# A change to a kernel

A Trainium2 kernel in Tile. Each change is traced through the code before it is run; then its result is given, and at the end why.

## The inputs

From the reference program:

~~~python
D_MODEL = 1024
BATCH = 1
SEQ = 512
DEPTH = 1
HEAD_DIM = 64
N_ATTN_HEADS = 8
N_HGRN_HEADS = 8
ATTN_WIDTH = N_ATTN_HEADS * HEAD_DIM
HGRN_WIDTH = N_HGRN_HEADS * HEAD_DIM
MIX_WIDTH = ATTN_WIDTH + HGRN_WIDTH
IN_PROJ_WIDTH = 3 * ATTN_WIDTH + 4 * HGRN_WIDTH
DILATED_CONFIGS = ((128, 1), (512, 4), (2048, 16))
ATTN_BLOCK = 128
HGRN_CHUNK = 32
N_GROUPS = 4
EXPERTS_PER_GROUP = 8
N_EXPERTS = N_GROUPS * EXPERTS_PER_GROUP
EXPERT_TOP_K = 2
D_EXPERT = 512
MOE_BLOCK = 128
EPS = 1e-6
DEPTH_2 = 2
GRID_W = 64
CTX_LEN = 256
N_EVEN = (DEPTH_2 + 1) // 2
N_ODD = DEPTH_2 // 2
D_FF = 4 * D_MODEL
N_MOD = 6
F32 = jnp.float32
MLA_HEADS = 8
MLA_NOPE = 64
MLA_ROPE = 32
MLA_V = 64
MLA_QK = MLA_NOPE + MLA_ROPE
MLA_Q_RANK = 3 * D_MODEL // 8
MLA_KV_RANK = D_MODEL // 4
ROPE_THETA = 10000.0
Q_BLOCK = 128
GLA_HEADS = 4
GLA_DK = 64
GLA_DV = 128
GLA_GATE_RANK = 16
GLA_GATE_NORM = 16.0
GLA_CHUNK = 64
GDN_HEADS = 8
GDN_DK = 64
GDN_DV = 128
GDN_CONV = 3
GDN_CHUNK = 64
def setup_inputs(seed=0):
    out = dict(first_inputs(seed))
    for name, value in second_inputs(seed + 1).items():
        if name != "x":
            out[name + "_2"] = value
    return out
def setup_inputs(seed=0):
    import zlib
    import numpy as np
    out = dict(_drawn_inputs(seed))
    spreads = {}
    factors = {'b_group': 4.838,
     'b_router': 4.939,
     'norm1_w_2': 2.678,
     'mla_q_norm_2': 8.0,
     'mla_w_uq_2': 3.189,
     'mla_kv_norm_2': 8.0,
     'gla_gate_bias_2': 8.0,
     'gla_o_norm_2': 7.632,
     'gdn_o_norm_2': 27.261,
     'norm2_w_2': 5.972}
    for name, (base, spread) in spreads.items():
        noise = np.random.default_rng([zlib.crc32(name.encode()), seed]).standard_normal(out[name].shape)
        drawn = base * np.exp(spread * noise) if base else spread * noise
        out[name] = jnp.asarray(drawn.astype(out[name].dtype))
    for name, factor in factors.items():
        out[name] = (out[name] * factor).astype(out[name].dtype)
    return out
~~~

## The kernel

This version passes the check below. Parts that the changes do not touch are left out, as marked.

~~~python
import math
from contextlib import ExitStack, contextmanager
import numpy as np
import concourse.bass as bass
import concourse.tile as tile
from concourse import mybir
F32 = mybir.dt.float32
F32R = mybir.dt.float32r
I32 = mybir.dt.int32
U32 = mybir.dt.uint32
AF = mybir.ActivationFunctionType
ALU = mybir.AluOpType
PSUM = bass.MemoryType.PSUM
AX = mybir.AxisListType
P = 128
# ... lines 16 to 57 left out
def consts_b2():
# ... lines 59 to 62 left out
    row, col = np.floor(t / 64), t % 64
# ... lines 64 to 77 left out
    same = p // 64 == f // 64
# ... lines 79 to 107 left out
class Ref:
# ... lines 109 to 115 left out
    def rearrange(self, *a, **k):
        return self._do("rearrange", a, k)
# ... lines 118 to 122 left out
    def shape(self):
# ... lines 124 to 129 left out
    def region(self):
        row = self.base.row
        p0, f0 = divmod(self.d.offset, row)
        p1, f1 = p0, f0
        for st, n in self.d.ap:
# ... lines 135 to 142 left out
    def __init__(self, make, row, tag=None, bufs=0, psum=False, dram=False, name=""):
        self._make, self.row, self.tag, self.bufs, self.psum, self.dram, self.name = make, row, tag, bufs, psum, dram, name
# ... lines 145 to 158 left out
        self.next = {}
    def tile(self, shape, dtype, name=None, tag=None, bufs=1, padded_shape=None):
        row = int(np.prod(shape[1:]))
        key = (tuple(shape), dtype)
        d = self.rec.dummies.get(key)
        if d is None:
            d = self.rec.dummies[key] = self.rec.dummy.dram_tensor(f"d{len(self.rec.dummies)}", tuple(shape), dtype, kind="Internal").ap()
        if tag is None:
            return Ref(Base(lambda _: self.pool.tile(list(shape), dtype, name=name, bufs=bufs), row, psum=self.psum, name=name), d)
        k = dict(padded_shape=padded_shape) if padded_shape is not None else {}
        def make(slot):
            if slot is None:
                slot = self.next[tag] = (self.next.get(tag, -1) + 1) % bufs
            return self.pool.tile(list(shape), dtype, name=name, tag=f"{tag}{slot}", bufs=1, **k)
        return Ref(Base(make, row, (id(self.pool), tag), bufs, self.psum, name=name), d)
# ... lines 174 to 184 left out
class Rec:
# ... lines 186 to 209 left out
    def call(self, eng, method, a, k):
# ... lines 211 to 229 left out
        mode = None
        if eng == "tensor":
            mode = tuple(32 if v <= 32 else 64 if v <= 64 else 128 for v in (a[1].shape[0], int(np.prod(a[1].shape[1:]))))
        elif eng == "gpsimd" and method != "memset" or eng == "vector" and sum(not r.base.psum for r in reads) > 1:
            mode = "port"
        if eng == "tensor":
            m, n = (int(np.prod(r.shape[1:])) for r in a[1:3])
            extra = c * (0.6 if method == "matmul" and m <= 64 and a[1].shape[0] <= 64 else 1.0)
            if method == "matmul":
                rows = n * (4 if a[1].d.dtype == F32 else 1) / 2.4 * a[1].shape[0] * min(m, 128) / 16384
# ... lines 240 to 242 left out
        if eng == "tensor" and u is not None and u.eng == "tensor" and u.key is out.base and u.cost < (600 if self.fine else 3000) and u.mode == mode:
            u.calls.append((eng, method, a, k))
# ... lines 245 to 247 left out
        else:
# ... lines 249 to 253 left out
            self.units.append(u)
# ... lines 255 to 263 left out
    def cost(self, eng, method, a, k, out, reads):
        n = int(np.prod(out.shape[1:])) if len(out.shape) > 1 else 1
        if eng == "tensor":
            if method == "transpose":
                return 55.0 + 0.43 * max(n, out.shape[0]), LAT
            kk, m = a[1].shape[0], int(np.prod(a[1].shape[1:]))
            n = int(np.prod(a[2].shape[1:]))
# ... lines 271 to 276 left out
        if method in ("dma_start", "indirect_dma_start"):
            size = min(int(np.prod(v.shape)) for v in [out] + reads[:1])
# ... lines 279 to 284 left out
        n = max([n] + [int(np.prod(r.shape[1:])) for r in reads])
# ... lines 286 to 305 left out
    def edges(self):
# ... lines 307 to 309 left out
        for u in self.units:
            u.need = [v.idx for b in u.need or () for v, _, w in b.acc if w]
            for ref, w in u.uses:
                b = ref.base
                if b.first is None:
# ... lines 315 to 317 left out
                    bases.append(b)
# ... lines 319 to 323 left out
                for v, r, vw in b.acc:
# ... lines 325 to 327 left out
                    if not (w and v is not u and reg[0] <= r[0] and r[1] <= reg[1] and reg[2] <= r[2] and r[3] <= reg[3]):
                        keep.append((v, r, vw))
                b.acc = keep
                b.acc.append((u, reg, w))
        for u in self.units:
# ... lines 333 to 336 left out
            for v, lat in u.pred.items():
                self.units[v].succ.append((u.idx, lat))
# ... lines 339 to 350 left out
    def defer(self):
# ... lines 352 to 361 left out
        for i in sorted(lazy):
# ... lines 363 to 366 left out
            while todo and not u.need:
                for s, _ in U[todo.pop()].succ:
                    if s not in seen:
                        seen.add(s)
                        if s in lazy:
                            todo.append(s)
# ... lines 373 to 376 left out
            for p in u.need or list(U[user].pred):
# ... lines 378 to 383 left out
                if v is not None and v < i and v not in u.pred:
                    u.pred[v] = 0.0
                    U[v].succ.append((i, 0.0))
    def schedule(self):
# ... lines 388 to 393 left out
        for u in U:
            u.part = (u.ph or "").split(".")[0]
            members.setdefault(u.part, []).append(u.idx)
        for b in bases:
# ... lines 398 to 400 left out
            for k, n, part in [(b.tag, b.bufs, None)] + [(k, self.caps[k], b.cap[0].split(".")[0]) for k in b.cap if k in self.caps]:
                g = groups.setdefault(k, (n, np.zeros(N + 1, np.int32), part))
                g[1][b.first:b.last + 1] += 1
                b.groups.append(g)
# ... lines 405 to 419 left out
        mode = None
# ... lines 421 to 428 left out
        def tiles(u):
            at, new = 0.0, []
            for b in u.uses.values():
                if b.live:
                    at = max(at, b.start)
                else:
                    new.append(b)
            for n, b in enumerate(new):
# ... lines 437 to 445 left out
        while len(order) < N:
            best = None
            for e in self.ENG:
# ... lines 449 to 453 left out
                while c:
# ... lines 455 to 463 left out
                    put.append((p, i))
# ... lines 465 to 495 left out
            if e == "tensor":
# ... lines 497 to 499 left out
                for g, x in enumerate(clock):
# ... lines 501 to 504 left out
                for g, x in enumerate(clock):
# ... lines 506 to 512 left out
            order.append(i)
# ... lines 514 to 571 left out
class Stream:
    def __init__(self, b, T, parts=8):
        self.b, self.T, self.sb, self.parts = b, T, b.sb, parts
        self.nc, self.c, self.I = b.nc, b.c, b.I
        self.flip, self.fresh = 0, False
        self.halves = [slice(0, T)]
    def t(self, w=None, dt=F32, name="t"):
        return self.sb.tile([P, w or self.T], dt, name=self.b.nm(name), tag="t", bufs=self.b.nt, padded_shape=[P, 512])
    def small(self, shape, dt=F32, name="s"):
        n = int(np.prod(shape[1:]))
        t = self.sb.tile([shape[0], n], dt, name=self.b.nm(name), tag="s", bufs=32, padded_shape=[P, 32])
        return t if len(shape) == 2 else t.rearrange("p (a b) -> p a b", b=shape[2])
    def blk(self, n, dt=F32, name="k", w=None):
        w = w or self.T
        per, r = 512 // w, []
# ... lines 587 to 590 left out
    def pq(self):
        return self.b.pq()
    def copy(self, out, p):
        self.flip ^= 1
        (self.nc.scalar.copy if self.flip else self.nc.vector.tensor_copy)(out, p)
    def wunit(self, ap, need, cols):
        nc, r = self.nc, []
        for o in range(0, ap.shape[1], 512):
            w = min(512, ap.shape[1] - o)
# ... lines 600 to 604 left out
            nc.scalar.copy(wh, raw)
# ... lines 606 to 613 left out
    def gemmT(self, units, xs, evict, k0=0, cols=256, halves=0):
# ... lines 615 to 617 left out
        def unit(W, ws, sl, u):
# ... lines 619 to 625 left out
            n = W.shape[0]
            nk = W.shape[2] // cols
            for j in range(n):
                if len(ws) == j:
                    ws.append(self.wunit(W[j], xh, cols))
# ... lines 631 to 647 left out
        for u in range(halves, len(units)):
            nc.fine = fresh and u == 0
            unit(units[u], ws[u], slice(0, self.T), u)
        nc.fine = False
    def project(self, units, xs, evict, first=0):
        if len(self.halves) == 1:
            return self.gemmT(units, xs, evict)
        for i, k in enumerate((first, 1 - first)):
            self.gemmT([W[k:k + 1] for W in units], xs, evict, k0=4 * k, halves=i * len(units))
    def gemmN(self, units, xs, evict):
        xh, xl = xs
        NB = self.T // P
        fresh, self.fresh = self.fresh, False
        for u, W in enumerate(units):
# ... lines 662 to 664 left out
            n = W.shape[0]
            nk = W.shape[2] // 256
# ... lines 667 to 677 left out
    def rstds(self, groups, n, heads=1):
        nc, c, T = self.nc, self.c, self.T
        ones = c["blk64"] if heads == 2 else c["ones"]
        def squares(g, sl):
# ... lines 682 to 684 left out
            for k, x in enumerate(tiles):
                q = qs[k]
                nc.scalar.activation(q, x[:, sl], AF.Square, scale=float(n) ** -0.5)
                if k == len(tiles) - 1 and k > 6:
                    add.append(q)
# ... lines 690 to 698 left out
        if len(groups) > 1:
            made = [squares(g, slice(0, T)) for g in range(len(groups))]
        def spread(g, sl=slice(0, T)):
# ... lines 702 to 704 left out
            for i, a in enumerate(sums):
# ... lines 706 to 722 left out
    def split(self, h, l, v):
        self.nc.scalar.copy(h, v)
        self.nc.vector.tensor_sub(l, v, h)
    def split_all(self, v):
        xs = self.blk(len(v), F32R, "xh"), self.blk(len(v), F32R, "xl")
        for k, a in enumerate(v):
            self.split(xs[0][k], xs[1][k], a)
        return xs
    def norm(self, x, gain, shift=None, halves=False):
# ... lines 732 to 734 left out
        for sl in self.halves if halves else [slice(0, self.T)]:
# ... lines 736 to 746 left out
class B:
    def __init__(self, tc, I, O):
        self.tc, self.nc, self.I, self.O = tc, Rec(tc), I, O
        self.es = ExitStack()
        self.n = 0
    def nm(self, s):
        self.n += 1
        return f"{s}{self.n}"
    def start(self):
        nc, tc = self.nc, self.tc
        e = self.es.enter_context
# ... lines 758 to 764 left out
    def pq(self):
        return self.ps.tile([P, 512], F32, name=self.nm("pq"), tag="pq", bufs=8)
    def consts(self, pool, g):
        t = pool.tile(list(PACKED[g][0].shape), F32, name="const_" + g)
# ... lines 769 to 771 left out
    def x_tiles(self, name, pool=None, T=512, load=None):
        r = []
        for j in range(2):
            t = (pool or self.cp).tile([P, 4, T], F32, name=self.nm(name), tag=f"x{T}{j}", bufs=1)
# ... lines 776 to 779 left out
    def mixer1(self, s, out):
        nc, tc, I, c = self.nc, self.tc, self.I, self.c
# ... lines 782 to 799 left out
        s.gemmT([W[u] for u in range(6, 12)], xs, lambda m, p: (
            nc.vector.tensor_scalar(hT[m], p, -80.0, None, op0=ALU.max) if 4 <= m < 8 else s.copy(hT[m], p)))
        s.gemmN([W[12], W[13]], xs, lambda u, t, p: s.copy(iN[t][:, u * 256:(u + 1) * 256], p))
# ... lines 803 to 807 left out
        s.gemmT([W[u] for u in range(0, 4)], xs, lambda m, p: s.copy(qkT[m], p))
        s.gemmN([W[4], W[5]], xs, lambda u, t, p: s.copy(vN[t][:, u * 256:(u + 1) * 256], p))
# ... lines 810 to 814 left out
        s.project([I["w_out"][u] for u in range(4)], mh, lambda m, p, sl=slice(None): nc.vector.tensor_add(x[m][:, sl], x[m][:, sl], p), 1)
        out += x
    def attn1(self, s, qkT, vN, ga, mix):
        nc, tc, c = self.nc, self.tc, self.c
        ao = s.blk(4, name="ao")
        for hp in range(4):
# ... lines 821 to 825 left out
            for i in range(4):
                n = (i + 1) * P
                prs, pTs = [], []
                for a in range(2):
# ... lines 830 to 845 left out
                    nc.scalar.copy(pT[:, :n], t[:, :n])
                    pTs.append(pT)
# ... lines 848 to 852 left out
            nc.scalar.copy(ao[hp], po)
# ... lines 854 to 857 left out
    def hgrn(self, s, hT, iN, lb, oml, gain, mix):
# ... lines 859 to 861 left out
        for i in range(2):
            a = s.t(name="hA")
            nc.gpsimd.memset(a, 0.0)
            Am.append(a.rearrange("p (b j) -> p b j", b=4))
        mask = c["causT32"].bitcast(U32)[:, None, :].to_broadcast([P, 4, P])
        for p in range(4):
# ... lines 868 to 892 left out
            for bk in range(4):
# ... lines 894 to 897 left out
                vm.append(v)
# ... lines 899 to 902 left out
            nc.scalar.copy(kN, kps)
# ... lines 904 to 937 left out
            nc.scalar.copy(o, po)
# ... lines 939 to 942 left out
def moe(b, s, x, fill):
    nc, tc, c, I = b.nc, b.tc, b.c, b.I
    T = 512
    V = nc.vector
# ... lines 947 to 973 left out
    def R(*shape, keep=False):
        n = int(np.prod(shape))
        if keep:
            a = b.cp.tile([P, n], F32, name=b.nm("rk"))
# ... lines 978 to 982 left out
        if len(shape) == 1:
            return a
        names = "abcd"[:len(shape)]
        return a.rearrange(f"p ({' '.join(names)}) -> p {' '.join(names)}", **dict(zip(names, shape)))
    bc = lambda a, shape: a.to_broadcast([P] + list(shape))
    L = R(4, 36)
    V.tensor_copy(L, pt[:, :144].rearrange("p (t e) -> p t e", t=4))
    for t in range(4):
        for j in range(2):
# ... lines 992 to 995 left out
            s.copy(hr, p)
# ... lines 997 to 1029 left out
    V.tensor_scalar(g1, e2, 1.0, None, op0=ALU.add)
# ... lines 1031 to 1037 left out
    A = R(4, 32)
    V.tensor_add(A, E[0], E[1])
    pr = s.pq()
    for t in range(4):
        nc.tensor.matmul(pr[:, t * 32:(t + 1) * 32], c["upper"], A[:, t], start=True, stop=t == 0)
        for u in range(t):
            nc.tensor.matmul(pr[:, t * 32:(t + 1) * 32], c["ones"], A[:, u], start=False, stop=u == t - 1)
    for t in range(4):
        nc.tensor.matmul(pr[:, 128:160], c["ones"], A[:, t], start=t == 0, stop=t == 3)
# ... lines 1047 to 1049 left out
    nb, st, inc = R(32), R(32), R(32)
# ... lines 1051 to 1053 left out
    one = R(32)
# ... lines 1055 to 1087 left out
        V.tensor_scalar(ps_, q, 64.0, 64.0, op0=ALU.mult, op1=ALU.add)
# ... lines 1089 to 1091 left out
        V.tensor_scalar(ov, rk, 64.0, None, op0=ALU.is_ge)
        V.scalar_tensor_tensor(bl, bl, 1.0, q, op0=ALU.add, op1=ALU.add)
# ... lines 1094 to 1098 left out
        row = c["row1" if i == 0 else "row2"][:, :, None]
# ... lines 1100 to 1124 left out
    def expert(nq, xix, yix, wsel):
        n = nq * 64
        m4 = lambda name, tag: b.sb.tile([P, 1024], F32, name=b.nm(name), tag=tag, bufs=2)
# ... lines 1128 to 1132 left out
        for j in range(2):
# ... lines 1134 to 1137 left out
            s.copy(xT[j], p[:, :4 * n].rearrange("p (k t) -> p k t", k=4))
        gu = [s.pq(), s.pq()]
        for w, W in enumerate((WG, WU)):
# ... lines 1141 to 1153 left out
        nc.scalar.copy(hT[:, :4 * n], p[:, :4 * n])
# ... lines 1155 to 1163 left out
        for m in range(2):
            s.copy(ys[:n, m * 512:(m + 1) * 512], y[m][:n])
# ... lines 1166 to 1184 left out
def combine(b, s, x, yd, g1, g2):
    nc, c = b.nc, b.c
    V = nc.vector
    z = []
    for t in range(4):
        for m in range(2):
# ... lines 1191 to 1195 left out
            z.append(y[0])
# ... lines 1197 to 1201 left out
class Block2:
    def __init__(self, b):
        self.b, self.nc, self.tc, self.c, self.I, self.cp = b, b.nc, b.tc, b.c, b.I, b.cp
# ... lines 1205 to 1210 left out
    def ada(self, s, l):
# ... lines 1212 to 1224 left out
        for g in range(3):
# ... lines 1226 to 1233 left out
            nc.scalar.copy(r, pp)
# ... lines 1235 to 1242 left out
        for i, nm in enumerate(("norm1", "norm2")):
            w = self.v[nm][:, 8 * l:8 * l + 8][:, :, None].to_broadcast([P, 8, 2])
            nc.vector.scalar_tensor_tensor(g[:, i], mod[:, 8 + 24 * i:16 + 24 * i], 1.0, w, op0=ALU.add, op1=ALU.mult)
        for st in range(2):
            q = {"g1": g[:, 0, :, st], "g2": g[:, 1, :, st]}
            for nm, o in (("s1", 0), ("gate1", 16), ("s2", 24), ("gate2", 40)):
                q[nm] = mod[:, o:o + 8, st]
# ... lines 1250 to 1254 left out
    def add_gated(self, x, gate):
        return lambda m, p, sl=slice(None): self.nc.vector.scalar_tensor_tensor(x[m][:, sl], p, gate[:, m:m + 1], x[m][:, sl],
                                                                                op0=ALU.mult, op1=ALU.add)
    def mlp(self, s, l, st, x, parts=None, xd=None):
        nc, I = self.nc, self.I
# ... lines 1260 to 1280 left out
        two = len(s.halves) == 2
# ... lines 1282 to 1285 left out
        for hf in parts:
            hh, hl = s.blk(n, F32R, "hh"), s.blk(n, F32R, "hl")
            def ev(m, p, sl=slice(0, s.T)):
# ... lines 1289 to 1297 left out
    def even(self, s, x, st, keep):
        nc, tc, I = self.nc, self.tc, self.I
        NB = s.T // P
# ... lines 1301 to 1304 left out
        s.gemmT([W[u] for u in range(3)], xs, lambda m, p, sl=slice(None): s.copy(cqk[m][:, sl], p), halves=len(s.halves) - 1)
        gqk = s.blk(4, name="gqk")
        s.gemmT([W[u] for u in range(3, 5)], xs, lambda m, p: s.copy(gqk[m], p))
        gv = [s.t(512, name="gv") for _ in range(NB)]
        s.gemmN([W[7], W[8]], xs, lambda u, t, p: s.copy(gv[t][:, u * 256:(u + 1) * 256], p))
        gg = s.blk(4, name="gg")
        s.gemmT([W[u] for u in range(5, 7)], xs, lambda m, p: s.copy(gg[m], p))
# ... lines 1312 to 1335 left out
    def mla(self, s, cqk, kx, ao, st, keep):
        nc, c, I, v = self.nc, self.c, self.I, self.v
        V, PE = nc.vector, nc.tensor
        T, NB = s.T, s.T // P
# ... lines 1340 to 1351 left out
        s.gemmN([I["w_uv"][u] for u in range(2)], ckv,
                           lambda u, t, p: s.copy(vN[t][:, u * 256:(u + 1) * 256], p))
        cq = s.norm(cqk[:3], v["qn"])
# ... lines 1355 to 1363 left out
        for grp in range(2):
            kT, qT = s.blk(4, name="kT"), s.blk(4, name="qT")
            def ev_k(m, p):
                for a in range(2):
                    nc.scalar.copy(kT[2 * m + a][:64], p[64 * a:64 * a + 64])
# ... lines 1369 to 1372 left out
            def ev_q(m, p):
                if not rope:
                    nc.scalar.copy(qT[m][:96], p[:96])
                    return
                nc.scalar.copy(qT[m][:64], p[:64])
# ... lines 1378 to 1381 left out
            s.gemmT([I["w_uq"][2 * grp + u] for u in range(2)], cq, ev_q)
# ... lines 1383 to 1388 left out
            for j in range(2):
                hp = 2 * grp + j
                for hf in range(T // 256):
# ... lines 1392 to 1395 left out
                    for a in range(2):
# ... lines 1397 to 1403 left out
                        for i in range(2):
                            PE.matmul(s2v[:, i], q[i], k2, start=True, stop=True)
                        V.tensor_reduce(m, s2v, AX.X, ALU.max)
                        if lat:
                            ss = [s.pq() for _ in range(2)]
                            for i in range(2):
                                PE.matmul(ss[i], q[i], kT[h][:96], start=True, stop=True)
# ... lines 1411 to 1419 left out
                        if lat:
                            for i in range(2):
                                pa.append(s.t(512, name="pa"))
# ... lines 1423 to 1429 left out
                        pr.append([(pa[i], pbv[:, i]) if lat else (pbv[:, i],) for i in range(2)])
# ... lines 1431 to 1433 left out
                    for n, (part, kb, vv) in enumerate(blocks):
                        tp = s.pq()
                        for a in range(2):
                            for i in range(2):
                                PE.transpose(tp[:, (2 * a + i) * P:(2 * a + i + 1) * P], pr[a][i][part][:, kb * P:(kb + 1) * P],
                                             c["ident"])
                        pT = s.t(512, name="pT")
                        s.copy(pT, tp)
                        for a in range(2):
                            h = 2 * hp + a
                            PE.matmul(po[64 * a:64 * a + 64, :256], vv[:, h * 64:(h + 1) * 64], pT[:, a * 256:(a + 1) * 256],
                                      start=n == 0, stop=n == len(blocks) - 1)
                    s.copy(ao[hp][:, hf * 256:(hf + 1) * 256], po[:, :256])
    def gla(self, s, gqk, gv, gg, kx, init, final, go):
        nc, c, v = self.nc, self.c, self.v
        T, NB, NC = s.T, s.T // P, s.T // 64
        V = nc.vector
        i16 = 1.0 / 16.0
        for p in range(2):
            po = [s.pq() for _ in range(2)]
            for z in range(2):
# ... lines 1455 to 1486 left out
                nc.scalar.copy(kN, kps[:, :T])
# ... lines 1488 to 1502 left out
                for i, n in enumerate(order):
# ... lines 1504 to 1513 left out
                for h in range(2):
# ... lines 1515 to 1519 left out
                    A = s.t(name="gA")
                    nc.gpsimd.memset(A, 0.0)
                    V.copy_predicated(A.rearrange("p (b j) -> p b j", j=P), mask, pa[:, :T].rearrange("p (b j) -> p b j", j=P))
                    As.append(A)
# ... lines 1524 to 1533 left out
            for h in range(2):
                nc.scalar.copy(o[h], po[h][:, :T])
            rs = s.rstds([[o[0]], [o[1]]], 128)
            for h in range(2):
                hh = 2 * p + h
                V.scalar_tensor_tensor(o[h], o[h], v["glan"], rs(h), op0=ALU.mult, op1=ALU.mult)
                self.silu(s, gg[hh])
                V.tensor_mul(o[h], o[h], gg[hh])
    def conv(self, y, p, i):
        nc = self.nc
        w = [self.v["conv"][:, 16 * t + i:16 * t + i + 1] for t in range(3)]
        nc.scalar.activation(y, p, AF.Copy, scale=w[1])
        nc.vector.scalar_tensor_tensor(y[:, 1:], p[:, :-1], w[0], y[:, 1:], op0=ALU.mult, op1=ALU.add)
        nc.vector.scalar_tensor_tensor(y[:, :-1], p[:, 1:], w[2], y[:, :-1], op0=ALU.mult, op1=ALU.add)
    def blocks(self, s, x):
# ... lines 1549 to 1555 stand in the diff
            n = 8 * NB
# ... lines 1557 to 1572 stand in the diff
        T, NB, NC = s.T, s.T // P, s.T // 64
        full = st == 0
        mod = self.mods[1, st]
        W = I["gdn_w_in"]
        xs = s.norm(x, mod["g1"], shift=mod["s1"], halves=True)
        sub = nc.sub
        lab = s.t(name="lab")
        def ev_ab(m, p, sl=slice(0, T)):
            t, u = s.t(name="ab")[:, sl], s.t(name="ab")[:, sl]
            sg, bs = c["absign"][:64], v["abb"][:64]
            nc.scalar.activation(t[:64], p[:64], AF.Abs, bias=bs, scale=sg)
            V.tensor_scalar(u[:64], p[:64], sg, bs, op0=ALU.mult, op1=ALU.add)
            nc.scalar.activation(t[:64], t[:64], AF.Exp, scale=-1.0)
# ... lines 1586 to 1596 left out
        half = [slice(0, 64), slice(64, 128)]
        chunk = lambda m, k: NC - 1 - m if k else m
        pt = s.pq()
        for m in range(NB):
            for k in range(2):
                n = chunk(m, k)
                PE.matmul(pt[half[k], m * 64:(m + 1) * 64], lab[:64, n * 64:(n + 1) * 64], c["ident"][:64, :64], start=True, stop=True)
# ... lines 1604 to 1607 left out
        for k in range(2):
            for e in range(2):
                d = k ^ e
                V.tensor_copy(la[half[k], :, 8 * e:8 * e + 8], ptv[half[k], :, 8 * d:8 * d + 8])
                nc.scalar.activation(beta[half[k], :, 8 * e:8 * e + 8], ptv[half[k], :, 32 + 8 * d:40 + 8 * d], AF.Exp)
        pc = s.pq()
        w8 = NB * 8
        for e in range(2):
            PE.matmul(pc[:, e * w8:(e + 1) * w8], c[f"cum{e}"], la[:, :, 8 * e:8 * e + 8], start=True, stop=True)
        V.tensor_copy(g.rearrange("p t (d h) -> p t d h", d=2), pc[:, :2 * w8].rearrange("p (d t h) -> p t d h", d=2, h=8))
        PE.matmul(pc[:, 128:128 + NB * 16], c["blk64"], la, start=True, stop=True)
# ... lines 1619 to 1631 left out
        for k in range(2):
            PE.matmul(pe[:, k * NB * 16:(k + 1) * NB * 16], chb[:, k], la, start=True, stop=True)
        pev = pe[:, :2 * NB * 16].rearrange("p (c b d h) -> p b c d h", c=2, d=2, h=8)
        gd = gtt[:, 384:384 + NC * 8].rearrange("p (n h) -> p n h", h=8)
        for d in range(2):
            nc.scalar.activation(gd[half[d], :NB], pev[half[d], :, d, 0], AF.Exp)
            nc.scalar.activation(gd[half[d], NB:], pev[half[d], ::-1, 1 - d, 1], AF.Exp)
# ... lines 1639 to 1649 left out
        for t in range(NB):
            pk = s.pq()
            for m in range(4):
                PE.transpose(pk[:, m * P:(m + 1) * P], kP[m][:, t * P:(t + 1) * P], c["ident"])
            s.copy(kN[t], pk)
        def inner(rhs):
            r = []
            for m in range(NB):
# ... lines 1658 to 1660 left out
                for h in range(8):
                    q, a = h // 2, h % 2
                    for k in range(2):
                        PE.matmul(pp[a][half[k], q * 64:(q + 1) * 64], kP[q][half[a], m * P + k * 64:m * P + k * 64 + 64],
                                  rhs(q, m, k)[half[a]], start=True, stop=True)
                for a in range(2):
                    s.copy(Gv[:, :, a], pp[a][:, :256].rearrange("p (q j) -> p q j", j=64))
                r.append(G.rearrange("p (h j) -> p h j", j=64))
            return r
        G = inner(lambda q, m, k: kP[q][:, m * P + k * 64:m * P + k * 64 + 64])
        b3 = lambda a, n=64: a[:, :, None].to_broadcast([P, a.shape[1], n])
        m3 = lambda a, n=P, h=8: a[:, None, :].to_broadcast([n, h, 64])
        t3 = lambda name: s.t(512, name=name).rearrange("p (h j) -> p h j", j=64)
        tx = lambda name: [s.t(512, name=name).rearrange("p (h j) -> p h j", j=P) for _ in range(2)]
        flat = lambda a: a.rearrange("p h j -> p (h j)")
        def zero(tiles):
            nc.late = True
            for t in tiles:
# ... lines 1679 to 1685 stand in the diff
            for ei, e in enumerate(es[i]):
                for m in range(NB):
                    rq = t3("rq")
                    nc.gpsimd.tensor_mul(rq, b3(la[:, m, 8 * e:8 * e + 8]), m3(c[f"gf{e}"]))
                    pd = s.pq()
                    PE.matmul(pd, c[f"cum{e}"], flat(rq), start=True, stop=True)
                    A = t3("A")
                    nc.scalar.activation(flat(A), pd, AF.Exp)
                    V.tensor_mul(A, A, G[m])
# ... lines 1695 to 1705 stand in the diff
                for d in range(2):
                    o, r = slice((2 * q + d) * ne, (2 * q + d + 1) * ne), slice(32 * q, 32 * q + 32)
                    nc.sync.dma_start((A, B_)[d][o], Ad[i][r, d * ne:(d + 1) * ne, r].rearrange("r h j -> h r j"))
                    if d:
                        nc.scalar.copy(A[o], B_[o].rearrange("p r j -> p j r"))
            Tm = z4("hT")
            nc.gpsimd.memset(Tm, 0.0)
            nc.gpsimd.memset(Tm.rearrange("p r j -> p (r j)")[:, ::33], 1.0)
            E = nc.gpsimd if i else V
            pr = s.t(256, name="hp")[:4 * ne]
            for j in range(31):
                p2 = pr[:, :(31 - j) * (j + 1)].rearrange("p (r w) -> p r w", w=j + 1)
                E.tensor_mul(p2, A[:, j + 1:, j:j + 1].to_broadcast([4 * ne, 31 - j, j + 1]),
                             Tm[:, j:j + 1, :j + 1].to_broadcast([4 * ne, 31 - j, j + 1]))
                E.tensor_sub(Tm[:, j + 1:, :j + 1], Tm[:, j + 1:, :j + 1], p2)
            nc.scalar.copy(A, Tm.rearrange("p r j -> p j r"))
# ... lines 1722 to 1751 stand in the diff
            halves(i)
        qP = QK = None
        vd = nc.dram(self.tc.dram_tile([NB, P, 1024], F32, name=f"gdnv{st}"))
        gd_ = nc.dram(self.tc.dram_tile([P, 8, 512], F32, name="gdng")) if full else None
        def queries():
            sub("q")
            qT = s.blk(4, name="qT")
            s.gemmT([W[u] for u in range(6, 8)], xs, lambda m, p: self.conv(qT[m], p, m))
            for m in range(4):
                self.silu(s, qT[m])
            rs = s.rstds([[t] for t in qT], 1, heads=2)
            for q in range(4):
# ... lines 1764 to 1767 left out
            QK.extend(inner(lambda q, m, k: qP[m][:, q, half[k]]))
        def values():
            sub("v")
            for j in range(2):
# ... lines 1772 to 1779 left out
                for t in range(NB):
                    pk = s.pq()
                    for m in range(4):
                        PE.transpose(pk[:, m * P:(m + 1) * P], vP[m][:, t * P:(t + 1) * P], c["ident"])
                    vs = s.t(512, name="vs")
                    s.copy(vs, pk)
                    nc.sync.dma_start(vd[t][:, j * 512:(j + 1) * 512], vs)
        def gates():
            sub("g")
            for u in range(8, 12):
                gg = [s.t(name="gg") for _ in range(2)]
                s.gemmT([W[u]], xs, lambda m, p: s.copy(gg[m], p))
# ... lines 1792 to 1829 left out
        def operands(m, e):
            sub("opd")
            TTx = inverse(m, e)
            dc = slice(8 * e, 8 * e + 8)
            kv = kN[m].rearrange("p (h j) -> p h j", j=64)
            kbg, ke, vb = t3("kbg"), tx("ke"), tx("vb")
            nc.gpsimd.tensor_mul(kbg, kv, b3(bg[:, m, dc]))
            for j in range(2):
                h = slice(4 * j, 4 * j + 4)
                he = slice(8 * e + 4 * j, 8 * e + 4 * j + 4)
                (V if j else nc.gpsimd).tensor_mul(ke[j].rearrange("p h (c j) -> p h c j", c=2), kv[:, h, None, :].to_broadcast([P, 4, 2, 64]),
                                                   kx[:, m, he, :, None].to_broadcast([P, 4, 2, 64]))
                nc.sync.dma_start(flat(vb[j]), vd[m][:, j * 512:(j + 1) * 512])
# ... lines 1843 to 1864 stand in the diff
            qx = qkx = None
            if full:
                ri = t3("ri")
                nc.gpsimd.tensor_mul(ri, b3(la[:, m, dc]), m3(c[f"gi{e}"]))
                p2 = s.pq()
                PE.matmul(p2, c[f"Q{e}"], flat(ri), start=True, stop=True)
                D = t3("D")
                nc.scalar.activation(flat(D), p2, AF.Exp)
                V.tensor_mul(D, D, QK[m])
                pe = s.pq()
                for q in range(4):
                    PE.matmul(pe[:, q * P:(q + 1) * P], hs[:16, q].rearrange("p h j -> p (h j)"), pair(gm[e][:16], m),
# ... lines 1877 to 1880 left out
                qx, qkx = tx("qx"), tx("qkx")
                zero(qx)
                for j in range(2):
                    V.tensor_mul(qkx[j].rearrange("p h (c j) -> p h c j", c=2), D[:, 4 * j:4 * j + 4, None, :].to_broadcast([P, 4, 2, 64]),
                                 c[f"gx{e}"].rearrange("p (c j) -> p c j", c=2)[:, None].to_broadcast([P, 4, 2, 64]))
                    for d in range(2):
                        for a in range(2):
                            nc.gpsimd.tensor_mul(qx[j].rearrange("p (q a) i -> p q a i", a=2)[half[d], :, a, half[d]],
                                                 qP[m][half[a], 2 * j:2 * j + 2, half[d ^ e]], egv[half[a], 2 * j:2 * j + 2, half[d ^ e]])
            return us, wx, ke, qx, qkx
        xs = [[None] * 8, [None] * 8]
        def outputs(n):
# ... lines 1893 to 1897 left out
            on, sq, gn = o[n], t3("sq"), t3("gn")
# ... lines 1899 to 1901 left out
            PE.matmul(pr, c["ones"], flat(sq), start=True, stop=True)
            s.rsqrt(r, pr, u)
            nc.gpsimd.tensor_mul(gn, on, gn)
            V.tensor_mul(flat(gn), flat(gn), r)
            on = gn
            cs = slice(n * 64, n * 64 + 64)
            for h in range(8):
                nc.scalar.copy(xs[0][h][:, cs], on[:, h])
                (V if h % 2 else nc.gpsimd).tensor_sub(xs[1][h][:, cs], on[:, h], xs[0][h][:, cs])
        def steps():
            nonlocal S
            for step in range(NC):
# ... lines 1914 to 1917 left out
                for j in range(2):
# ... lines 1919 to 1923 left out
                    for i in range(4):
                        PE.matmul(pv[:, i * P:(i + 1) * P], wx[j][:, i], S[j][:, i], start=True, stop=True)
                    V.tensor_sub(u, u, pv)
                    if not (full and last):
                        ps = s.pq()
                        for i in range(4):
                            PE.matmul(ps[:, i * P:(i + 1) * P], ke[j][:, i], uv[:, i], start=True, stop=True)
                        V.tensor_add(flat(Sn[j]), flat(Sn[j]), ps)
                    if full:
                        po = s.pq()
                        for i in range(4):
                            PE.matmul(po[:, i * P:(i + 1) * P], S[j][:, i], qx[j][:, i], start=True, stop=False)
                            PE.matmul(po[:, i * P:(i + 1) * P], uv[:, i], qkx[j][:, i], start=False, stop=True)
                        pj = po.rearrange("p (h d i) -> p h d i", d=2, i=64)
                        for d in range(2):
                            n = NC - 1 - step if d else step
                            if j == 0:
                                o[n] = t3("o")
                                if step >= NB:
                                    nc.sync.dma_start(flat(o[n]), od[n])
                            dst = o[n][:, 4 * j:4 * j + 4]
                            if step < NB:
                                nc.scalar.copy(dst, pj[:, :, d])
                                if j == 1:
                                    nc.sync.dma_start(od[n], flat(o[n]))
                            else:
                                V.tensor_add(dst, dst, pj[:, :, d])
# ... lines 1951 to 1989 left out
def prep2(inp):
# ... lines 1991 to 2019 left out
    cq, ckv, kpe, gq, gk, gv, gg, gl = (w[:, o[i]:o[i + 1]] for i in range(8))
    sw = np.arange(32).reshape(2, 2, 8)[:, ::-1].reshape(-1)
    pad = np.zeros((1024, 32), np.float32)
    r["even_w_in"] = wtile(np.concatenate([cq, ckv, kpe, kpe[:, sw], gl, pad, gq, gk, gg, gv], axis=1))
# ... lines 2024 to 2038 left out
RK = {"ada0": (7.4, 12.23), "ada1": (5.29, 9.04), "comb": (3.63, 6.4), "end": (1.5, 3.24), "evenC": (1.97, 5.86),
# ... lines 2040 to 2046 left out
      "oddL.q": (4.69, 0.99), "oddL.step": (2.6, 5.79), "oddL.v": (-1.02, 0.05), "zero": (5.62, 8.54)}
CAPS = {".xc": 68, ":x2561": 15, "ada0.ar": 153, "ada0.pq": 3, "ada0:pq": 13, "ada1.ar": 12, "ada1.aw": 10, "ada1.pq":
# ... lines 2049 to 2072 left out
      "moe.ys": 18, "moe:m4x": 11, "moe:m4y": 8, "moe:pq": 25, "oddC.G": 49, "oddC.S": 5, "oddC.TTx": 41, "oddC.Tx":
      72, "oddC.Z": 5, "oddC.ab": 2, "oddC.chb": 381, "oddC.gt": 131, "oddC.hA": 3, "oddC.hB": 3, "oddC.hT": 39,
      "oddC.hp": 21, "oddC.kN": 2, "oddC.kP": 50, "oddC.kT": 17, "oddC.kbg": 2, "oddC.ke": 22, "oddC.kx": 32,
      "oddC.lab": 10, "oddC.pq": 78, "oddC.raw": 5, "oddC.ru": 29, "oddC.s": 37, "oddC.sg": 48, "oddC.sq": 19,
      "oddC.u": 71, "oddC.vP": 2, "oddC.vT": 25, "oddC.vb": 76, "oddC.vs": 86, "oddC.wh": 90, "oddC.wl": 6, "oddC.wx":
      16, "oddC.xh": 35, "oddC.xl": 13, "oddC.y": 26, "oddC:pq": 7, "oddC:s": 7, "oddC:z4": 7, "oddL.A": 7, "oddL.Ax":
      6, "oddL.D": 61, "oddL.S": 4, "oddL.TTx": 19, "oddL.Tx": 40, "oddL.Z": 15, "oddL.ab": 47, "oddL.chb": 83,
      "oddL.eg": 23, "oddL.gT": 2, "oddL.gg": 18, "oddL.gm": 6, "oddL.gn": 2, "oddL.gt": 9, "oddL.hA": 25, "oddL.hB":
      31, "oddL.hT": 12, "oddL.hp": 8, "oddL.hs": 42, "oddL.kN": 8, "oddL.kP": 86, "oddL.kT": 4, "oddL.kbg": 32,
# ... lines 2082 to 2084 left out
      "oddL.wh": 18, "oddL.wl": 31, "oddL.xh": 19, "oddL.y": 9, "oddL:s": 14, "oddL:z4": 9, "zero.zero": 5}
ORDER = (9900, 3.991), (3500, 0.082)
AHEAD = 6
def program(tc, I, out):
# ... lines 2089 to 2098 left out
    with b.es:
# ... lines 2100 to 2115 left out
        with tc.tile_pool(name="pB", bufs=1) as pool:
            b.sb, b.nt = Pool_(nc, pool), 72
            part("zero", RK["zero"], b.consts, b.sb, "gdn")
# ... lines 2119 to 2136 left out
            part("zero", RK["zero"], bb.blocks, s, x)
# ... lines 2138 to 2151 left out
def kernel(**inputs):
# ... lines 2153 to 2157 left out
    aps = {k: nc.dram_tensor(k, v.shape, F32, kind="ExternalInput").ap() for k, v in arr.items()}
# ... lines 2159 to 2165 left out
~~~

## The check

Each version is built for the chip and then run in the instruction-level simulator with its race detector on. The run must end, and the outputs must be finite and agree with the reference within bounds. A version can fail by a data race, a semaphore race, a deadlock, NaN or inf, wrong values, a read of memory that it has not written, or a refusal by the build. The simulator fills memory that was never written with NaN and refuses most reads of bytes that still belong to an earlier tile. Tile gives a tile its slot at its first write; tiles of one tag take their slots in the order in which the code first writes them, while other ready work may be reordered; a deadlock over slots is found when the kernel is built.

## Change 1, to the kernel above

~~~diff
--- before.py
+++ after.py
@@ -1549,7 +1549,7 @@
         nc = self.nc
         self.scratch = []
         nc.late, nc.need = True, {t.base for t in x}
-        z = s.t(512, name="zero").rearrange("p (h j) -> p h j", j=P)
+        z = s.t(512, name="zero").rearrange("p (h j) -> p h j", j=64)
         nc.gpsimd.memset(z, 0.0)
         nc.late, nc.need = False, None
         for st, NB in ((0, 4), (1, 2)):
@@ -1557,16 +1557,13 @@
             es = [(0, 1)] if 4 * n <= 64 else [(0,), (1,)]
             tile = lambda nm, *w: nc.dram(self.tc.dram_tile(list(w), F32, name=f"gdn{nm}{st}"))
             Ad = [tile(f"A{i}", 64, 2 * len(e) * n, 64) for i, e in enumerate(es)]
-            Ax_ = [[tile(f"Ax{e}{m}", P, 8, P) for m in range(NB)] for e in range(2)]
-            Tx_, TTx_ = ([tile(f"{nm}{e}", P, n, P) for e in range(2)] for nm in ("Tx", "TTx"))
-            self.scratch.append((es, Ad, Ax_, Tx_, TTx_))
-        for es, Ad, Ax_, Tx_, TTx_ in self.scratch[::-1]:
+            Tx_, TTx_ = ([tile(f"{nm}{e}", P, n, 64) for e in range(2)] for nm in ("Tx", "TTx"))
+            self.scratch.append((es, Ad, Tx_, TTx_))
+        for es, Ad, Tx_, TTx_ in self.scratch[::-1]:
             for e in range(2):
-                for m in range(len(Ax_[e])):
-                    for j in range(2):
-                        h = slice(8 * m + 4 * j, 8 * m + 4 * j + 4)
-                        for a in (Ax_[e][m][:, 4 * j:4 * j + 4], Tx_[e][:, h], TTx_[e][:, h]):
-                            nc.sync.dma_start(a, z)
+                for a in (Tx_[e], TTx_[e]):
+                    for h in range(0, a.shape[1], 8):
+                        nc.sync.dma_start(a[:, h:h + 8], z)
     def odd(self, s, x, st, sd, before=None):
         nc, c, I, v = self.nc, self.c, self.I, self.v
         V, PE = nc.vector, nc.tensor
@@ -1679,7 +1676,11 @@
                 nc.gpsimd.memset(t, 0.0)
             nc.late = False
         n = 8 * NB
-        es, Ad, Ax_, Tx_, TTx_ = self.scratch[st]
+        es, Ad, Tx_, TTx_ = self.scratch[st]
+        def of_pair(a, m):
+            return a.rearrange("p (j m h) c -> p m j (h c)", j=2, h=4)[:, m]
+        def by_half(a):
+            return a.rearrange("p (j h) c -> p j (h c)", j=2)
         def halves(i):
             sub(f"inv{i}")
             ne = len(es[i]) * n
@@ -1695,11 +1696,8 @@
                     nc.gpsimd.tensor_mul(A, A, b3(beta[:, m, 8 * e:8 * e + 8]))
                     for k in range(2):
                         d = k ^ e
-                        o = d * ne + ei * n + 8 * m
-                        nc.sync.dma_start(Ad[i][:, o:o + 8], A[half[k]])
-                        a, b = (0, 32) if d else (32, 0)
-                        r = slice(64 * k + a, 64 * k + a + 32)
-                        nc.sync.dma_start(Ax_[e][m][r, :, 64 * k + b:64 * k + b + 32], A[r, :, b:b + 32])
+                        o = d * ne + ei * n
+                        nc.sync.dma_start(of_pair(Ad[i][:, o:o + n], m), by_half(A[half[k]]))
             z4 = lambda nm: self.b.sb.tile([P, 1024], F32, name=self.b.nm(nm), tag="z4", bufs=4)[:4 * ne].rearrange("p (r j) -> p r j", j=32)
             A, B_ = z4("hA"), z4("hB")
             for q in range(2):
@@ -1722,30 +1720,45 @@
             for ei, e in enumerate(es[i]):
                 for k in range(2):
                     for q in range(2):
-                        d, r = k ^ e, slice(64 * k + 32 * q, 64 * k + 32 * q + 32)
+                        d, cq = k ^ e, slice(32 * q, 32 * q + 32)
                         o = (2 * q + d) * ne + ei * n
-                        for t, dst in (((A, Tm)[1 - d], Tx_), ((A, Tm)[d], TTx_)):
-                            nc.sync.dma_start(dst[e][r, :, r].rearrange("r h j -> h r j"), t[o:o + n])
+                        nc.sync.dma_start(TTx_[e][64 * k + 32 * q:64 * k + 32 * q + 32, :, cq].rearrange("r h j -> h r j"),
+                                          (A, Tm)[d][o:o + n])
+                        for j in range(2):
+                            r0, h0 = 64 * (k ^ j) + 32 * q, j * n // 2
+                            nc.sync.dma_start(Tx_[e][r0:r0 + 32, h0:h0 + n // 2, cq].rearrange("r h j -> h r j"),
+                                              (A, Tm)[1 - d][o + h0:o + h0 + n // 2])
             sub("")
         def inverse(m, e):
             sub("inv")
-            Ax, Tx, Z, TTx = tx("Ax"), tx("Tx"), t3("Z"), tx("TTx")
-            for j in range(2):
-                h = slice(8 * m + 4 * j, 8 * m + 4 * j + 4)
-                nc.sync.dma_start(TTx[j], TTx_[e][:, h])
-                nc.sync.dma_start(Ax[j], Ax_[e][m][:, 4 * j:4 * j + 4])
-                nc.sync.dma_start(Tx[j], Tx_[e][:, h])
-            col = [(t.rearrange("p h (b j) -> p h b j", j=32)[:, :, ::3] if e else
-                    t.rearrange("p h (b j) -> p h b j", j=32)[:, :, 1:3]) for t in TTx]
-            def products(lhs, rhs):
-                p = s.pq()
-                for h in range(8):
-                    PE.matmul(p[:, h * 64:(h + 1) * 64], lhs[h // 4][:, h % 4], rhs(h), start=True, stop=True)
-                return p
-            nc.scalar.copy(flat(Z), products(Ax, lambda h: col[h // 4][:, h % 4]))
-            p2 = products(Tx, lambda h: Z[:, h]).rearrange("p (h b j) -> p h b j", b=2, j=32)
-            for j in range(2):
-                V.tensor_sub(col[j], col[j], p2[:, 4 * j:4 * j + 4])
+            Ax, Tx, TTx = t3("Ax"), t3("Tx"), t3("TTx")
+            Z = s.t(256, name="Z")
+            nc.sync.dma_start(by_half(TTx), of_pair(TTx_[e], m))
+            i = next(i for i, v in enumerate(es) if e in v)
+            for k in range(2):
+                o = (k ^ e) * len(es[i]) * n + es[i].index(e) * n
+                nc.sync.dma_start(by_half(Ax[half[k]]), of_pair(Ad[i][:, o:o + n], m))
+            nc.sync.dma_start(by_half(Tx), of_pair(Tx_[e], m))
+            col = [slice(32, 64) if k == e else slice(0, 32) for k in range(2)]
+            Z = [z.rearrange("p (h j) -> p h j", j=32) for z in (Z[:, :P], Z[:, P:])]
+            p1, p2 = [s.pq(), s.pq()], [s.pq(), s.pq()]
+            for h in range(4):
+                for j in range(2):
+                    for k in range(2):
+                        PE.matmul(p1[k][half[k ^ j], h * 32:(h + 1) * 32], Ax[half[k], 4 * j + h], TTx[half[k], 4 * j + h, col[k]],
+                                  start=True, stop=True)
+            for k in range(2):
+                nc.scalar.copy(flat(Z[k]), p1[k][:, :P])
+            for h in range(4):
+                for j in range(2):
+                    for k in range(2):
+                        PE.matmul(p2[k ^ j][half[k], h * 32:(h + 1) * 32], Tx[half[k ^ j], 4 * j + h], Z[k][half[k ^ j], h],
+                                  start=True, stop=True)
+            for k in range(2):
+                r0 = 64 * k + 32 * (k ^ e)
+                for j in range(2):
+                    dst = TTx[r0:r0 + 32, 4 * j:4 * j + 4, col[k]]
+                    V.tensor_sub(dst, dst, p2[k ^ j][r0:r0 + 32, :P].rearrange("p (h j) -> p h j", j=32))
             sub("opd")
             return TTx
         for i in range(len(es)):
@@ -1843,22 +1856,24 @@
                 V.tensor_mul(vb[j], vb[j], b3(beta[:, m, he], P))
             wx = tx("wx")
             zero(wx)
-            pw = s.pq()
+            pw = [s.pq(), s.pq()]
             for h in range(8):
-                PE.matmul(pw[half[h % 2], h // 2 * P:(h // 2 + 1) * P], kbg[:, h], TTx[h // 4][:, h % 4], start=True, stop=True)
-            pwv = pw.rearrange("p (q i) -> p q i", i=P)
+                for k in range(2):
+                    PE.matmul(pw[k][half[h % 2], h // 2 * 64:h // 2 * 64 + 64], kbg[half[k], h], TTx[half[k], h], start=True, stop=True)
+            pwv = [t[:, :256].rearrange("p (q i) -> p q i", i=64) for t in pw]
             us = []
             for j in range(2):
                 for d in range(2):
                     for a in range(2):
                         dst = wx[j].rearrange("p (q a) i -> p q a i", a=2)[half[d], :, a, half[d ^ e]]
                         if a:
-                            V.tensor_copy(dst, pwv[half[a], 2 * j:2 * j + 2, half[d ^ e]])
+                            V.tensor_copy(dst, pwv[d ^ e][half[a], 2 * j:2 * j + 2])
                         else:
-                            nc.scalar.copy(dst, pwv[half[a], 2 * j:2 * j + 2, half[d ^ e]])
+                            nc.scalar.copy(dst, pwv[d ^ e][half[a], 2 * j:2 * j + 2])
                 pu = s.pq()
                 for i in range(4):
-                    PE.matmul(pu[:, i * P:(i + 1) * P], TTx[j][:, i], vb[j][:, i], start=True, stop=True)
+                    for k in range(2):
+                        PE.matmul(pu[half[k], i * P:(i + 1) * P], TTx[half[k], 4 * j + i], vb[j][half[k], i], start=True, stop=True)
                 u = s.t(512, name="u")
                 nc.scalar.copy(u, pu)
                 us.append(u)
~~~

### Trace

1. The hunks in order.
- `blocks`: `z` becomes `[P,8,64]`; the DRAM tiles `Ax_` go; `Tx_` and `TTx_` become `[P,n,64]`, zeroed eight heads per DMA.
- `of_pair`, `by_half`: the head index becomes `j*(n/2) + 4m + h`.
- `halves`: `Ad` is written in that order; the `Ax_` store goes.
- Stores to `TTx_` and `Tx_`: columns `cq`, and `Tx_` rows swapped by `k ^ j`.
- `inverse`: `Ax`, `Tx`, `TTx` are single tiles of tag `t`; `Ax` is read from `Ad`; four `pq` tiles; 64×64 matmuls; four `tensor_sub`.
- `operands`: `pw` is two banks; `pu` stays one bank, written per half.

2. Shapes. For `st=0`, n=32, `es=[(0,),(1,)]`, ne=32 and `Ad` is `[64,64,64]`. For `st=1`, n=16, `es=[(0,1)]`, ne=32 and `Ad` is again `[64,64,64]`. `o = d*ne + ei*n` gives 0 and 32, or 0, 16, 32 and 48; the last slice ends at 64. `of_pair` yields `[64,2,256]`, as does `by_half(A[half[k]])`. The merge `(h c)` is contiguous because the head stride is 64. The zero loop sends `[P,8,64]` to `a[:, h:h+8]` for h up to 24 or 8, so all of `Tx_` and `TTx_` is written.

3. Is the new order used by every reader? The loads into `hA` and `hB` copy ranges of `ne` entries without decoding them, so partition `o + j*n/2 + 4m + h` holds head `4j+h` of pair m. The `TTx_` store keeps that index, and `of_pair(TTx_[e], m)` decodes it. For `Tx_`, `h0 = j*n//2` is 0 and 16 (or 0 and 8) on both sides. With st=1, e=1, k=0, q=1, j=1: d=1, o=3·32+16=112, source partitions 120:128, rows 96:128, heads 8:16. The load in `inverse` uses `(k ^ e)*len(es[i])*n + es[i].index(e)*n`, equal to the writer's `o`. Writer and readers agree.

4. Does the full `A` in place of its off-diagonal block alter the result? `col[k]` is 32:64 when k==e; the old view for e=0 took blocks 1 and 2 (32:64 of half 0, 0:32 of half 1), and for e=1 blocks 0 and 3, which is the same choice.
- d=0: the old `Ax` held rows 32:64, columns 0:32. `TTx[.., 32:64]` is nonzero only on rows 32:64. Z rows 0:32 equal the old product; Z rows 32:64 gain the diagonal block's term.
- `Tx` is zero outside its 32×32 diagonal blocks, so `p2` rows 0:32 draw only on Z rows 0:32. The extra rows are products of finite values, so zero times them stays zero.
- `r0 = 64*k + 32*(k ^ e)` selects rows 0:32 of the half for d=0 and rows 32:64 for d=1, where the old block had columns 32:64.
The polluted rows are never subtracted.

5. The swap, run for h=0. (j=0,k=0): `p1[0][0:64]`; (0,1): `p1[1][64:128]`; (1,0): `p1[0][64:128]`; (1,1): `p1[1][0:64]`. Over h=0..3 both banks are written on all 128 partitions, columns 0:128, exactly what `nc.scalar.copy(flat(Z[k]), p1[k][:, :P])` reads. Chunk k, head `4j+h` lies at `Z[k][half[k^j], h]`, and its `Tx` was stored at rows `64*(k^j)`, so both operands start on the same partition. The output `p2[k^j][half[k]]` is read back as `p2[k ^ j][r0:r0+32]`, inside `half[k]`. Every matmul has `start=True, stop=True`, so a cleared written-bit harms no accumulation.

6. Legality. The matmul operands start at partition 0 or 64, fp32, outputs 32 to 128 columns inside one bank. `tensor_sub` has one PSUM input, one SBUF input, and 32 partitions from 0, 32, 64 or 96. No DMA or GpSimd instruction touches PSUM. On the SBUF side of each DMA the partition is dim 0. Nothing here invites a refusal.

7. `pw`. `pw[k][half[h%2], (h//2)*64:…]` covers columns 0:256 on both halves; h=7, k=1 writes `pw[1][64:128, 192:256]`. The old read `pwv[half[a], q, half[d^e]]` was chunk `d^e`, now `pwv[d ^ e][half[a], q]`. The values match, and the ScalarE and VectorE readers of one tile are serialised by Tile.

8. Row tiles against banks. The Trainium skill, "PSUM — Partial Sum Buffer", quotes AWS that different row tiles may not use one bank at once, and reports the measured collision for one bank × quadrant. `p1[k]` takes only operands from `half[k]`, `p2[k^j]` only from `half[k^j]`, `pw[k]` only from `half[k]`: one row tile per bank in all three.

9. `pu` differs. `PE.matmul(pu[half[k], i*P:(i+1)*P], TTx[half[k], 4*j+i], vb[j][half[k], i], …)` alternates k=0 and k=1 with only queue order between them. Trip i=0: row tile 0 writes partitions 0:64, row tile 64 writes partitions 64:128, both columns 0:128 of one bank. Trip i=3 does the same at columns 384:512. Do two row tiles meet in a quadrant? Row tile 0 always writes quadrants 0 and 1, row tile 64 always quadrants 2 and 3, because `half[k]` indexes the output and both inputs. Under the bank × quadrant unit, which the same page defines as the collision unit, the pair is disjoint. Under AWS's whole-bank wording it is a conflict, and that page records no measurement of two row tiles in separate quadrants. The values equal the old block-diagonal product, and all of `pu` is written before `nc.scalar.copy(u, pu)`.

10. Ordering and removed work. The new read of `Ad` follows its writer by a read-after-write on a DRAM tile made through `nc.dram`, the route already carrying the `hA` loads, and nothing rewrites `Ad`. The removed `Ax_` stores and zero fills guarded only `Ax_`. The subtraction into `TTx` follows the `p1` matmuls through Z and `p2`.

11. Slots. `inverse` holds at most four of the eight `pq` slots, and `p1` is free after the two copies; `pw` holds two. Tag `t` use falls from seven tiles to four per call. The lines of `schedule` that apply `CAPS` are left out.

12. Weighing. Indices, coverage and algebra all close, so wrong values, NaN and unwritten reads are not expected. The riskiest new access is the pair of row-tile writes into the single bank `pu`; the index `pu[half[k], …]` keeps them in disjoint quadrants. If the detector judges by whole bank, the run would fail as a bank conflict. The quadrant reading is the likelier, so the forecast is a pass, with a data race as the main alternative.

Verdict before the run: it passes the check (chance of passing: 62 in 100).

### Result

The version passed the check.

## Why change 1 passed

A near version failed with a data race:

~~~text
PsumBankConflict: PSUM bank conflict (core 0): PE WRITE(pq3753_16438) and the earlier PE WRITE(pq3753_16438) both use PSUM bank 5, partitions 64-95, and nothing orders them: the earlier instruction is PE instruction #7380 and engine PE is only synchronized with PE instructions through #7340. PSUM collision: two Tensor Engine matmuls from different row tiles (stationary operands at SBUF partitions 64 and 0, tiling mode 64x64) write the same PSUM bank quadrant (partitions 64-127 and 64-127) without ordering. The PE array runs different row tiles of one tiling mode concurrently; on trn2 this is NRT error 1004 (PSUM_COLLISION) at 4 or more fp32 columns per matmul and silently wrong sums at 1-2 c [cut]
~~~

From that version to this one (the hunks that bear on the fault; 2 others are left out):

~~~diff
--- before.py
+++ after.py
@@ -1741,17 +1741,23 @@
             nc.sync.dma_start(by_half(Tx), of_pair(Tx_[e], m))
             col = [slice(32, 64) if k == e else slice(0, 32) for k in range(2)]
-            p1, p2 = s.pq(), s.pq()
-            for h in range(8):
-                for k in range(2):
-                    PE.matmul(p1[half[k ^ h // 4], h * 32:(h + 1) * 32], Ax[half[k], h], TTx[half[k], h, col[k]], start=True, stop=True)
-            nc.scalar.copy(flat(Z), p1[:, :256])
-            for h in range(8):
-                for k in range(2):
-                    z = half[k ^ h // 4]
-                    PE.matmul(p2[half[k], h * 32:(h + 1) * 32], Tx[z, h], Z[z, h], start=True, stop=True)
+            Z = [z.rearrange("p (h j) -> p h j", j=32) for z in (Z[:, :P], Z[:, P:])]
+            p1, p2 = [s.pq(), s.pq()], [s.pq(), s.pq()]
+            for h in range(4):
+                for j in range(2):
+                    for k in range(2):
+                        PE.matmul(p1[k][half[k ^ j], h * 32:(h + 1) * 32], Ax[half[k], 4 * j + h], TTx[half[k], 4 * j + h, col[k]],
+                                  start=True, stop=True)
+            for k in range(2):
+                nc.scalar.copy(flat(Z[k]), p1[k][:, :P])
+            for h in range(4):
+                for j in range(2):
+                    for k in range(2):
+                        PE.matmul(p2[k ^ j][half[k], h * 32:(h + 1) * 32], Tx[half[k ^ j], 4 * j + h], Z[k][half[k ^ j], h],
+                                  start=True, stop=True)
             for k in range(2):
                 r0 = 64 * k + 32 * (k ^ e)
-                dst = TTx[r0:r0 + 32, :, col[k]]
-                V.tensor_sub(dst, dst, p2[r0:r0 + 32, :256].rearrange("p (h j) -> p h j", j=32))
+                for j in range(2):
+                    dst = TTx[r0:r0 + 32, 4 * j:4 * j + 4, col[k]]
+                    V.tensor_sub(dst, dst, p2[k ^ j][r0:r0 + 32, :P].rearrange("p (h j) -> p h j", j=32))
             sub("opd")
             return TTx
@@ -1851,10 +1857,9 @@
             wx = tx("wx")
             zero(wx)
-            pw = s.pq()
+            pw = [s.pq(), s.pq()]
             for h in range(8):
                 for k in range(2):
-                    PE.matmul(pw[half[h % 2], h // 2 * P + k * 64:h // 2 * P + k * 64 + 64], kbg[half[k], h], TTx[half[k], h],
-                              start=True, stop=True)
-            pwv = pw.rearrange("p (q i) -> p q i", i=P)
+                    PE.matmul(pw[k][half[h % 2], h // 2 * 64:h // 2 * 64 + 64], kbg[half[k], h], TTx[half[k], h], start=True, stop=True)
+            pwv = [t[:, :256].rearrange("p (q i) -> p q i", i=64) for t in pw]
             us = []
             for j in range(2):
~~~

The change cuts matmuls over 128 partitions into 64×64 ones fed from SBUF partitions 0 and 64, which are two row tiles. The deciding rule comes from the near version's message and from the Trainium skill, "PSUM — Partial Sum Buffer": unordered matmuls of different row tiles of one tiling mode must not write the same bank × quadrant.

The near version broke it in three single-bank tiles. In `p1[half[k ^ h // 4], …]`, partitions 64:128 take row tile 64 for h below 4 and row tile 0 from h=4; `p2` mirrors this. In `pw[half[h % 2], …]`, consecutive k=0 and k=1 write the same half. The message shows stationary operands at 64 and 0 both writing partitions 64-127; it does not say which tile `pq3753_16438` is. `p1` is likely, since it comes first in code and its first clash, at h=4 and k=0, falls on partitions 64:128, whereas the first clash in `p2` or `pw` falls on partitions 0:64.

The passing version gives each row tile its own bank: `p1[k]`, `p2[k ^ j]`, `pw[k]`.

`pu` shares one bank, but `pu[half[k], …]` keeps each row tile in its own two quadrants, and the simulator accepted it. AWS's wording in that page forbids two row tiles in one bank at once; this `pu` pattern on a chip: not run.

The trace in hindsight. The forecast was right. Step 8 decided it: "one row tile per bank in all three" holds against the code, and those are the lines the near version lacked. Step 9's doubt over `pu` is settled for the checker, which did not refuse row tiles in disjoint quadrants; it stays open for the chip. Step 10 assumed that `nc.dram` tiles carry read-after-write order, and step 11 rested on left-out lines of `schedule`; the pass bears both out in the simulator.

To carry over. When a matmul is split so that its operands start at SBUF partitions 0 and 64, list for each PSUM tile which row tile writes each quadrant; a quadrant of one bank written by both in one tiling mode, with only queue order between them, is a collision.
